# A change to a kernel

A Trainium2 kernel in raw Bass. Each change is traced through the code before it is run; then its result is given, and at the end why.

## The inputs

From the reference program:

~~~python
D_MODEL = 1024
BATCH = 1
SEQ = 256
DEPTH = 2
RMS_EPS = 1e-5
SSD_EXPAND = 2
SSD_INNER = SSD_EXPAND * D_MODEL
SSD_HEAD_DIM = 64
SSD_HEADS = SSD_INNER // SSD_HEAD_DIM
SSD_STATE = 128
SSD_GROUPS = 4
SSD_HPG = SSD_HEADS // SSD_GROUPS
SSD_CONV = 4
SSD_CHUNK = 128
SSD_CONV_CH = SSD_INNER + 2 * SSD_GROUPS * SSD_STATE
ATTN_HEAD_DIM = 128
ATTN_KV_HEADS = D_MODEL // ATTN_HEAD_DIM
ATTN_PATTERNS = ((128, 1), (512, 4), (2048, 16))
ATTN_N_PAT = len(ATTN_PATTERNS)
ATTN_Q_HEADS = ATTN_N_PAT * ATTN_KV_HEADS
ATTN_OUT = ATTN_KV_HEADS * ATTN_HEAD_DIM
ATTN_BLOCK = 128
ROPE_THETA = 500000.0
ROPE_DIM = ATTN_HEAD_DIM // 4
FFN_HIDDEN = -(-8 * D_MODEL // (3 * 256)) * 256
_SEGMENTS = (SSD_INNER, SSD_CONV_CH, SSD_HEADS, ATTN_Q_HEADS * ATTN_HEAD_DIM,
             ATTN_OUT, ATTN_OUT, D_MODEL, D_MODEL)
IN_SPLITS = tuple(int(s) for s in np.cumsum(_SEGMENTS)[:-1])
N_IN = int(sum(_SEGMENTS))
PLE_DIM = 256
MIX_WIDTH = D_MODEL
RET_HEAD_DIM = 128
def setup_inputs(seed=0):
    out = dict(first_inputs(seed))
    for name, value in second_inputs(seed + 1).items():
        if name != "x":
            out[name + "_2"] = value
    return out
def setup_inputs(seed=0):
    import zlib
    import numpy as np
    out = dict(_drawn_inputs(seed))
    spreads = {}
    factors = {'d_skip': 4.931,
     'ssd_norm': 2.779,
     'ret_norm_g_2': 5.82,
     'q_norm_g_2': 8.0,
     'k_norm_g_2': 8.0,
     'ple_norm_g_2': 4.488,
     'rel_bias_2': 6.977}
    for name, (base, spread) in spreads.items():
        noise = np.random.default_rng([zlib.crc32(name.encode()), seed]).standard_normal(out[name].shape)
        drawn = base * np.exp(spread * noise) if base else spread * noise
        out[name] = __import__('jax').numpy.asarray(drawn.astype(out[name].dtype))
    for name, factor in factors.items():
        out[name] = (out[name] * factor).astype(out[name].dtype)
    return out
~~~

## The kernel

This version passes the check below. Parts that the changes do not touch are left out, as marked.

~~~python
from contextlib import ExitStack
import numpy as np
import concourse.bass as bass
from concourse import mybir
F32 = mybir.dt.float32
F32R = mybir.dt.float32r
U16 = mybir.dt.uint16
ALU = mybir.AluOpType
ACT = mybir.ActivationFunctionType
AX = mybir.AxisListType
P = 128
D = 1024
# ... lines 13 to 30 left out
RING = 3
CH = 2048
# ... lines 33 to 84 left out
        self.sem, self.base, self.n = sem, 0, 0
# ... lines 86 to 93 left out
        self.sem, self.per = sem, per
    def at(self, layer, n):
        return layer * self.per + n
def bc(ap, *shape):
    return ap.to_broadcast([P, *shape])
def build(nc, stream, pars, const1, const2, onehot, relb, final_g, ple_g, w_x, out, rev):
    ctx = ExitStack()
    with ctx:
# ... lines 102 to 105 left out
        W = sb("w_raw", [P, RING, CH])
        WH = sb("w_high", [P, RING, CH], F32R)
        WL = sb("w_low", [P, RING, CH], F32R)
# ... lines 109 to 126 left out
        ps = ctx.enter_context(nc.psum_tensor("ps", [P, 8, 512], F32))
# ... lines 128 to 136 left out
        at = [0]
        def cut(n, start=None):
            if start is None:
                start, at[0] = at[0], at[0] + n
            return X[:, start:start + n]
        def early(name, part, tile, n, dt=F32):
            at_byte = b_at + (part * 24 + tile) * S * 4
            return nc.alloc_sbuf_tensor_at(name, [P, n], dt, offset=at_byte)
        xpad = early("xpad", 0, 8, 4 * (S + TAPS))[:, :].rearrange("p (j s) -> p j s", j=4)
        rinv_rows = early("rinv_rows", 0, 13, S)[:, :]
        xdt = early("xdt", 0, 16, T * 512)[:, :].rearrange("p (t n) -> p t n", t=T)
        conv = early("conv", 0, 20, 4 * S)[:, :].rearrange("p (j s) -> p j s", j=4)
        EM = [early(f"ssd_decay{i}", 1, 16 + 4 * i, HPG * P)[:, :].rearrange("p (e l) -> p e l", e=HPG)
              for i in range(2)]
        DR = [early(f"decay_rows{t}", 1, 8 + 4 * t, HPG * P, F32R) for t in range(T)]
        def words(name, at_col, shape):
            return nc.alloc_sbuf_tensor_at(name, [P, *shape], U16, offset=x_at + at_col * 4)
        BC0 = cut(2048)
        BC = BC0.rearrange("p (j s) -> p j s", j=8)
        gate_s = BC0.rearrange("p (t n) -> p t n", t=T)
        Y_AT = at[0]
# ... lines 158 to 163 stand in the diff
        xds = cut(512)
        yoff = cut(512)
        Q_AT = at[0]
        Q0 = cut(3072)
        qT = Q0.rearrange("p (g h s) -> p g h s", g=NPAT, h=4)
        sg = Q0[:, 0:1024].rearrange("p (i t n) -> p i t n", i=2, t=T)
        ac = Q0[:, 1024:2048].rearrange("p (i k t n) -> p i k t n", i=2, k=2, t=T)
        ac_words = [Q0[:, 1024 + i * 512:1536 + i * 512].bitcast(U16).rearrange("p (n h) -> p n h", h=2) for i in range(2)]
        act_half = [words(f"act_halves{i}", i * 512, [1024]) for i in range(2)]
        act_turn = [words(f"act_turned_halves{i}", 1024 + i * 512, [8, P]) for i in range(2)]
        actT = Q0[:, 2048:3072].rearrange("p (i n) -> p i n", i=2)
        actT_words = [Q0[:, 2048 + i * 512:2560 + i * 512].bitcast(U16).rearrange("p (n h) -> p n h", h=2) for i in range(2)]
        E_AT = at[0]
        E0 = cut(1536)
        dtT = E0[:, 1024:1280]
        cumT = nc.alloc_sbuf_tensor_at("cum_rows", [P, P], F32R, offset=x_at + (E_AT + 1024) * 4)
        cum_hl = nc.alloc_sbuf_tensor_at("cum_high_low", [P, T, GROUPS, 2, HPG], F32R, offset=x_at + (E_AT + 1280) * 4)
        sc1, sc0 = E0[:, 0:768], E0[:, 768:1152]
# ... lines 182 to 212 left out
        at[0] = 0
# ... lines 214 to 270 left out
        dtx, dta, dte, dtu, dtd, dtz, dtl = (tiny(T * HEADS) for _ in range(7))
# ... lines 272 to 285 left out
        head_ss = [tiny(T * 4) for _ in range(3)]
# ... lines 287 to 347 left out
        set_up = sem("set_up")
# ... lines 349 to 423 left out
        h_loaded = [sem(f"h_loaded{i}") for i in range(4)]
        late_loaded = sem("late_loaded")
        half_loaded = [sem(f"half_loaded{i}") for i in range(2)]
        half_high = sem("half_high")
        half_split = sem("half_split")
        masks_loaded = sem("masks_loaded")
        rev_stored = sem("rev_stored")
        stored = sem("stored")
        rev_loaded = sem("rev_loaded")
        ones_ready = sem("ones_ready")
        bias_loaded = sem("bias_loaded")
        vector_chain, scalar_chain = Chain(sem("vector_chain")), Chain(sem("scalar_chain"))
        block = ctx.enter_context(nc.Block())
        XT = (2, 5, 8, 11)
        ZT = (6, 9, 12, 14)
        QK = (("k0", 3, 1, 15), ("q0", 7, 1, 21), ("q2", 10, 1, 27), ("q4", 13, 1, 33),
              ("k1", 17, 1, 44), ("q1", 19, 0, 46), ("q3", 20, 2, 46), ("q5", 21, 1, 47))
        QK_SPLIT = (12, 20, 26, 32, 42, 44, 46, 47)
# ... lines 442 to 449 stand in the diff
        assert [TILES1.index(q[0]) for q in QK] == [q[1] for q in QK]
        assert all(TILES1[i] == f"x{g}" for g, i in enumerate(XT)) and all(TILES1[i] == f"z{g}" for g, i in enumerate(ZT))
        RET_SPLIT, RET_MERGE = (6, 8), (9, 11)
        def tok(t):
            return slice(t * P, (t + 1) * P)
        def four(ap):
            return ap.rearrange("p (j n) -> p j n", j=4)
        def words_of(ap):
# ... lines 458 to 463 stand in the diff
        def _(sp):
            def load_h(q):
                t, i = QUARTERS[q]
                sp.dma_start(h[:, t, half_of(i)], w_x[t * P:(t + 1) * P, half_of(i)]).then_inc(h_loaded[q], 16)
            def load_rows(l, g, t):
                if g == 0:
                    sp.wait_ge(rows_masked.sem, rows_masked.at(l, 1))
                    sp.wait_ge(cumt_out.sem, cumt_out.at(l, 1))
                else:
                    sp.wait_ge(row_ps.sem, row_ps.at(l, 2 * (g - 1) + t + 1))
                n = t * 2 * HEADS + g * 2 * HPG
                sp.dma_start(DR[t][0:2, :].bitcast(F32), cumT[n:n + 2 * HPG, :].bitcast(F32)).then_inc(rows_loaded[t].sem, 16)
            def turn_qk(l, c):
                for n, at_c in enumerate(QK_SPLIT):
                    m = QK_TURN[n]
                    if c == at_c + 3:
                        sp.wait_ge(words_split.sem, words_split.at(l, m + 1))
                        sp.dma_start_transpose(qk_turn[n].rearrange("p (m r) -> p m r", r=P), qk_half[n])\
                            .then_inc(words_turned[m % 3].sem, 16)
            def turn_x(l, c):
                for g, i in enumerate(XT):
                    m = X_TURN[g]
                    if c == 2 * i + 9:
                        sp.wait_ge(words_split.sem, words_split.at(l, m + 1))
                        sp.dma_start_transpose(x_back.rearrange("p (m r) -> p m r", r=P),
                                               x_half.rearrange("p h t j n -> p (h t j n)")).then_inc(words_turned[m % 3].sem, 16)
# ... lines 490 to 498 left out
            def turn_p(l, c):
                for n, s in enumerate(HEAD_AT[:7]):
                    if c == s + 6:
                        sp.wait_ge(p_split.sem, p_split.at(l, n + 1))
                        sp.dma_start_transpose(p_back[n // 4][:, :, :], p_half[n // 4][:, :, :].rearrange("p h k n -> p (h k n)"))\
                            .then_inc(p_turned.sem, 16)
            def load(idx, slot, block, off, n):
                sp.wait_ge(split_done, idx + 1)
                sp.dma_start(W[:, slot, 0:n], stream[bass.ds(block * P, P), off:off + n]).then_inc(w_loaded[slot], 16)
            def load_half(c, i, loaded):
                sp.dma_start(part_of(W, c, i), stream[c * P:(c + 1) * P, i * CH // 2:(i + 1) * CH // 2]).then_inc(loaded, 16)
            load_h(0)
            load_h(1)
            load_half(0, 0, half_loaded[0])
            load_half(0, 1, w_loaded[0])
            load_h(2)
            load_h(3)
            load_half(1, 0, half_loaded[1])
            load_half(1, 1, w_loaded[1])
# ... lines 518 to 526 stand in the diff
                    if l == 0 and c == 2:
                        sp.dma_start(con[:, K_TRI:N_CONST1], const1[:, K_TRI:N_CONST1]).then_inc(masks_loaded, 16)
                    for g, i in enumerate(XT):
                        for t in range(T):
                            if c == (13 if g == 0 else 2 * i + 6 + 2 * t):
                                load_rows(l, g, t)
                sp.wait_ge(ffn_weighted.sem, ffn_weighted.at(l, 4))
                sp.dma_start(par[:, :], pars[bass.ds((l + 1) * P, P), :]).then_inc(par_loaded, 16)
                for c in range(70, CHUNKS1 + 1):
                    k = c - DOWN_AT
                    if c < DOWN_AT:
                        load(l * CHUNKS1 + c, c % RING, l * BLOCKS1 + c, 0, CH)
                    elif c < FULL_AT:
                        load(l * CHUNKS1 + c, c % RING, l * BLOCKS1 + DOWN_AT + k // 2, k % 2 * D, D)
                    else:
                        load(l * CHUNKS1 + c, c % RING, l * BLOCKS1 + c - SINGLES // 2, 0, CH)
                    for j in range(NGU):
                        if c == GU_AT + 2 * j + 8:
                            sp.wait_ge(act_split.sem, act_split.at(l, j + 1))
# ... lines 546 to 551 left out
            for l in range(L):
                for c in range(l == 0, CHUNKS2):
                    k = l * CHUNKS2 + c
                    load(BASE2 + k, k % RING, L * BLOCKS1 + k, 0, CH)
                    for n in range(2):
                        if c == RET_SPLIT[n] + 3:
                            sp.wait_ge(ret_split.sem, ret_split.at(l, n + 1))
                            sp.dma_start_transpose(ret_back[n].rearrange("p (m r) -> p m r", r=P), ret_half[n])\
                                .then_inc(ret_turned[n].sem, 16)
                    if l + 1 < L and c == GATE_AT + 2:
                        sp.wait_ge(ret_weighted.sem, ret_weighted.at(l, T))
                        sp.dma_start(par[:, :], pars[bass.ds((l + L + 1) * P, P), :]).then_inc(par_loaded, 16)
            for q, (t, i) in enumerate(QUARTERS):
                sp.wait_ge(out_ready, q + 1)
                sp.dma_start(out[t * P:(t + 1) * P, half_of(i)], h[:, t, half_of(i)]).then_inc(stored, 16)
            sp.wait_ge(par_loaded, 2 * L * 16)
            sp.wait_ge(stored, 4 * 16)
        @block.tensor
        def _(pe):
            def products(o, hi, lo, whi, wlo, start, stop, **kw):
                nc.tensor.matmul(o, hi, whi, start=start, stop=False, **kw)
                nc.tensor.matmul(o, hi, wlo, start=False, stop=False, **kw)
# ... lines 574 to 580 stand in the diff
                    pe.wait_ge(start_h.sem, start_h.at(l - 1, q + 1))
                else:
                    pe.wait_ge(h_loaded[q], 16)
                if q >= 2:
                    pe.wait_ge(start_weighted.sem, start_weighted.at(l, q - 1))
                for j in range(4):
                    last = turn(ps[:, 4 + q % 2, tok(j)], h[:, t, tok(4 * i + j)])
                last.then_inc(start_cols.sem, 1)
            def merged_turn(l, q):
                t, i = QUARTERS[q]
                pe.wait_ge(merged_rows.sem, merged_rows.at(l, q + 1))
                for j in range(4):
                    last = turn(ps[:, 4 + q, tok(j)], rows[:, t, tok(4 * i + j)])
                last.then_inc(merged_cols.sem, 1)
            def ffn_turn(l, q):
                t, i = QUARTERS[q]
                pe.wait_ge(ffn_h.sem, ffn_h.at(l, q + 1))
                pe.wait_ge(merged_ready.sem, merged_ready.at(l, q + 1))
# ... lines 599 to 725 left out
            def by_rows(parts, banks, hi, lo, first, last_k, wait_for, between=None, t0_done=None):
                for t in range(T):
                    for slot, ks in parts:
                        wait_for(t, ks)
                        for half in range(2):
                            for kk, k in enumerate(ks):
                                w = slice(kk * D + half * 512, kk * D + half * 512 + 512)
                                last = products(ps[:, banks[2 * t + half], :], hi[:, k, tok(t)], lo[:, k, tok(t)],
                                                WH[:, slot, w], WL[:, slot, w], k == first, k == last_k)
                    if t == 0 and t0_done is not None and ks[-1] == last_k:
# ... lines 736 to 739 left out
            def by_quarters(parts, banks, hi, lo, last_k, wait_for, quarter_done, turned):
                for q, (t, half) in enumerate(QUARTERS):
                    for slot, ks in parts:
                        if half == 0:
                            wait_for(t, ks)
                        for kk, k in enumerate(ks):
                            w = slice(kk * D + half * 512, kk * D + half * 512 + 512)
                            last = products(ps[:, banks[2 * t + half], :], hi[:, k, tok(t)], lo[:, k, tok(t)],
                                            WH[:, slot, w], WL[:, slot, w], False, k == last_k)
                        if q == 3:
                            last.then_inc(products_done, 1)
                    if q < 3:
                        last.then_inc(quarter_done.sem, 1)
                    if q in (1, 2):
                        turned(q - 1)
            def tiles_of(c):
                if c < ATT_AT:
                    return 2 * (c - SSD_AT), 2 * (c - SSD_AT) + 1
                if c < OUT_AT:
                    return 16 + 2 * (c - ATT_AT), 17 + 2 * (c - ATT_AT)
                if c < GU_AT:
                    return 2 * (c - OUT_AT), 2 * (c - OUT_AT) + 1
                if c < FULL_AT:
                    return (c - DOWN_AT,)
                return SINGLES + 2 * (c - FULL_AT), SINGLES + 2 * (c - FULL_AT) + 1
            def chunk(l, c):
                slot = c % RING
                if c + 1 in PAIRED1:
                    return
                parts = [(x % RING, tiles_of(x)) for x in ((c - 1, c) if c in PAIRED1 else (c,))] if c >= SSD_AT else None
# ... lines 770 to 776 stand in the diff
                        if TILES1[i - 2][0] in "xBC":
                            pe.wait_ge(xbc_out.sem, xbc_out.at(l, VEC_TILE[i - 2]))
                        else:
                            pe.wait_ge(tile_out.sem, tile_out.at(l, ACT_TILE[i - 2]))
                    if c == 0:
                        pe.wait_ge(start_ready.sem, start_ready.at(l, 2))
                    if c == 1:
# ... lines 784 to 792 stand in the diff
                            if c < 2 and l == 0 and ks[0] == 2 and j == 0:
                                pe.wait_ge(split_done, c + 1 + RING)
                            if c == 0 and l and j == 1:
                                start_turn(l, 3)
                            for k in ks:
                                w = slice(k * W_COLS + j * P, k * W_COLS + (j + 1) * P)
                                kk = 4 * half + k
                                o = ps[:, b + j // 2, (j % 2) * S:(j % 2 + 1) * S]
                                first = kk == 0 and j % 2 == 0
                                nc.tensor.matmul(o, WH[:, slot, w], uH[:, kk, :], start=first, stop=False, skip_group_check=True)
                                nc.tensor.matmul(o, WH[:, slot, w], uL[:, kk, :], start=False, stop=False, skip_group_check=True)
                                last = nc.tensor.matmul(o, WL[:, slot, w], uH[:, kk, :], start=False, stop=kk == KD - 1,
                                                        skip_group_check=True)
                    else:
                        for t in range(T):
                            for k in range(4):
                                w = slice(k * W_COLS, (k + 1) * W_COLS)
                                kk = 4 * half + k
                                last = products(ps[:, b + t, :], uH[:, kk, tok(t)], uL[:, kk, tok(t)], WH[:, slot, w],
                                                WL[:, slot, w], kk == 0, kk == KD - 1)
                elif c < ATT_AT:
                    def wait_for(t, ks):
                        if ks[0] == 0:
                            pe.wait_ge(tile_out.sem, tile_out.at(l, ACT_TILE[-1] - 1 + t))
                        pe.wait_ge(y_ready.sem, y_ready.at(l, 2 * (ks[0] // 4) + t + 1))
                    by_rows(parts, (0, 1, 2, 3), bH, bL, 0, 15, wait_for, t0_done=t0_done)
                elif c < OUT_AT:
                    def wait_for(t, ks):
                        if ks[0] == 16:
                            pe.wait_ge(ssd_gated.sem, ssd_gated.at(l, t + 1))
                        pe.wait_ge(o_ready.sem, o_ready.at(l, ks[1] - 15))
# ... lines 824 to 827 left out
                elif c < GU_AT:
                    def wait_for(t, ks):
                        pe.wait_ge(merged_ready.sem, merged_ready.at(l, 2 * (ks[0] // 4) + t + 1))
# ... lines 831 to 835 left out
                elif c < DOWN_AT:
# ... lines 837 to 840 left out
                    for t in range(T):
                        if c in (GU_AT, GU_AT + 1):
                            pe.wait_ge(ffn_ready.sem, ffn_ready.at(l, 2 * half + t + 1))
                        if c == GU_AT and t == 1:
                            ffn_turn(l, 3)
                        for k in range(4):
                            w = slice(k * W_COLS, (k + 1) * W_COLS)
                            kk = 4 * half + k
                            last = products(ps[:, b + t, :], uH[:, kk, tok(t)], uL[:, kk, tok(t)], WH[:, slot, w],
                                            WL[:, slot, w], kk == 0, kk == KD - 1)
                else:
                    def wait_for(t, ks):
                        if c == DOWN_AT and t == 1:
                            pe.wait_ge(act_rows.sem, act_rows.at(l, NGU - 1))
                        pe.wait_ge(act_ready.sem, act_ready.at(l, ks[-1] // 2 + 1))
                    if c in PAIRED1:
                        by_quarters(parts, (6, 7, 2, 3), bH, bL, KF - 1, wait_for, down_done, lambda q: start_turn(l + 1, q))
                    else:
# ... lines 859 to 866 stand in the diff
                    chunk(l, c)
            def heads_to_cols(o, src):
                for hh in range(4):
                    for t in range(T):
                        last = turn(ps[:, o + hh // 2, (hh % 2) * S + t * P:(hh % 2) * S + (t + 1) * P], src[:, t, tok(hh)])
                return last
            def ret_turn(l):
                pe.wait_ge(mpt_out.sem, mpt_out.at(l, 1))
                for t in range(T):
                    pe.wait_ge(merged_rows.sem, merged_rows.at(L + l, t + 1))
                    for j in range(4):
                        last = turn(ps[:, 4 + t, tok(j)], rows2[:, t, tok(j)])
                    last.then_inc(merged_cols.sem, 1)
            def mem_turn(l):
                for t in range(T):
                    pe.wait_ge(merged_rows.sem, merged_rows.at(L + l, T + t + 1))
                    for j in range(4):
                        last = turn(ps[:, 4 + t, tok(j)], rows2[:, t, tok(4 + j)])
# ... lines 885 to 958 left out
            def chunk2(l, c):
# ... lines 960 to 966 left out
                if c == PLE_AT:
                    pe.wait_ge(ple_split.sem, ple_split.at(l, 1))
                    for t in range(T):
                        pe.wait_ge(tile2_out.sem, tile2_out.at(l, 5 + t))
                        for half in range(2):
                            for k in range(2):
                                w = slice(k * D + half * 512, k * D + half * 512 + 512)
                                last = products(ps[:, 2 * t + half, :], bH[:, k, tok(t)], bL[:, k, tok(t)], WH[:, slot, w],
                                                WL[:, slot, w], k == 0, k == 1)
                        last.then_inc(*((ple_done.sem, 1) if t == 0 else (products_done, 1)))
                elif c < OUT2_AT:
# ... lines 978 to 981 left out
                    for t in range(T):
# ... lines 983 to 990 left out
                        for k in range(4):
                            w = slice(k * W_COLS, (k + 1) * W_COLS)
                            kk = 4 * half + k
                            last = products(ps[:, b + t, :], uH[:, kk, tok(t)], uL[:, kk, tok(t)], WH[:, slot, w],
                                            WL[:, slot, w], kk == 0, kk == KD - 1)
                    last.then_inc(products_done, 1)
                elif c < GATE_AT:
                    def wait_for(t, ks):
                        if ks[0] == 0:
                            pe.wait_ge(tile2_out.sem, tile2_out.at(l, NT2 - 1 + t))
                        if ks[0] < 4:
# ... lines 1002 to 1009 left out
                else:
                    def wait_for(t, ks):
                        pe.wait_ge(ffn_ready.sem, ffn_ready.at(L + l, 2 * (ks[0] // 4) + t + 1))
# ... lines 1013 to 1023 left out
        def _(act):
# ... lines 1025 to 1027 left out
            def split_high(l, c):
                n = D if DOWN_AT <= c < FULL_AT else CH
                act.wait_ge(w_loaded[c % RING], (l * (CHUNKS1 // RING) + c // RING + 1) * 16)
                act.wait_ge(products_done, l * CHUNKS1 + c + 1)
                nc.scalar.activation(WH[:, c % RING, 0:n], W[:, c % RING, 0:n], ACT.Copy).then_inc(high_ready, 1)
# ... lines 1033 to 1036 left out
            def high(q, src):
                t, i = QUARTERS[q]
                return nc.scalar.activation(uH[:, 4 * i:4 * i + 4, tok(t)], four(src), ACT.Copy)
            def start_to_high(l, q):
                act.wait_ge(start_weighted.sem, start_weighted.at(l, q + 1))
                high(q, colsF[:, q, :]).then_inc(start_high.sem, 1)
            def ffn_to_high(l, q):
                act.wait_ge(ffn_weighted.sem, ffn_weighted.at(l, q + 1))
                high(q, colsF[:, q, :]).then_inc(ffn_high.sem, 1)
            act.dma_start(con[:, 0:K_TRI], const1[:, 0:K_TRI]).then_inc(late_loaded, 16)
            act.wait_ge(set_up, 1)
            for l in range(L):
                chain.start(l * SCH1)
                nc.scalar.activation(spare[:, 0:1], spare[:, 1:2], ACT.Copy)
                if l:
                    split_high(l, 0)
                    start_to_high(l, 0)
                    act.wait_ge(start_h.sem, start_h.at(l - 1, 2))
                    squared(0)
                    squared(1)
                    start_to_high(l, 1)
                    split_high(l, 1)
                    start_to_high(l, 2)
                else:
# ... lines 1061 to 1067 stand in the diff
                    squared(1)
                    start_to_high(l, 2)
                    act.wait_ge(half_loaded[1], 16)
                    nc.scalar.activation(part_of(WH, 1, 0), part_of(W, 1, 0), ACT.Copy).then_inc(half_high, 1)
                start_to_high(l, 3)
                if l == 0:
                    act.wait_ge(w_loaded[1], 16)
                    nc.scalar.activation(part_of(WH, 1, 1), part_of(W, 1, 1), ACT.Copy).then_inc(high_ready, 1)
                if l:
                    act.wait_ge(start_h.sem, start_h.at(l - 1, 4))
                squared(2)
                squared(3).then_inc(start_squared.sem, 1)
                split_high(l, 2)
                act.wait_ge(start_sum.sem, start_sum.at(l, 1))
                nc.scalar.activation(ssum, ssum, ACT.Sqrt, bias=eps1, scale=1.0 / D).then_inc(start_root.sem, 1)
                split_high(l, 3)
                act.wait_ge(step_ps.sem, step_ps.at(l, 1))
                nc.scalar.activation(dtT[0:2 * HEADS, :], ps[0:2 * HEADS, 4, 0:S], ACT.Copy).then_inc(dtt_out.sem, 1)
                act.wait_ge(step_ps.sem, step_ps.at(l, 2))
                nc.scalar.activation(rinv_rows, ps[:, 5, 0:S], ACT.Copy).then_inc(rinv_out.sem, 1)
                for c in range(4, CHUNKS1):
# ... lines 1089 to 1154 left out
                    if c == 10:
                        act.wait_ge(step_ps.sem, step_ps.at(l, 5))
                        nc.scalar.activation(cumT[:, :], ps[:, 5, 0:P], ACT.Copy).then_inc(cumt_out.sem, 1)
                    if c == 10:
                        act.wait_ge(bc_ps.sem, bc_ps.at(l, 1))
                        nc.scalar.activation(btok, four(ps[:, 4, :]), ACT.Copy).then_inc(btok_out.sem, 1)
                    for n in range(8):
                        if c == QK_MERGE[n]:
# ... lines 1163 to 1170 left out
                            for t in range(T):
                                ins = nc.scalar.activation(
                                    o[:, :, tok(t)].bitcast(U16).rearrange("p j (r h) -> p h j r", h=2),
                                    qk_turn[n].rearrange("p (h t j r) -> p h t j r", h=2, t=T, j=4)[:, :, t], ACT.Copy)
                            ins.then_inc(qk_out.sem, 1)
                    for g, i in enumerate(XT):
# ... lines 1177 to 1186 left out
                        if c == 2 * i + 10:
# ... lines 1188 to 1190 left out
                            nc.scalar.activation(state, ps[:, 5, :], ACT.Copy).then_inc(state_out.sem, 1)
# ... lines 1192 to 1202 left out
                        if c == 2 * i + Y_HIGH[g]:
# ... lines 1204 to 1209 left out
                    for n in range(8):
                        if c == O_AT[n]:
                            act.wait_ge(o_ps.sem, o_ps.at(l, n + 1))
                            nc.scalar.activation(bH[:, 16 + n, :], ps[:, O_BANK[n], 0:S], ACT.Copy).then_inc(o_high.sem, 1)
# ... lines 1214 to 1219 left out
                    if c == HEAD_AT[7] + 4:
                        act.wait_ge(pt_ps.sem, pt_ps.at(l, 1))
                        act.wait_ge(o_ps.sem, o_ps.at(l, 7))
                        nc.scalar.activation(pT, ps[:, 7, 0:S + P], ACT.Copy).then_inc(pt_out.sem, 1)
# ... lines 1224 to 1243 left out
                    for j in range(NGU):
# ... lines 1245 to 1254 left out
                        if c == GU_AT + 2 * j + 7:
# ... lines 1256 to 1258 left out
                            nc.scalar.activation(actT_words[j % 2].rearrange("p n h -> p h n"),
                                                 act_turn[j % 2][:, :, :].rearrange("p (h m) n -> p h (m n)", h=2), ACT.Copy)\
                                .then_inc(act_whole.sem, 1)
                        if c == GU_AT + 2 * j + 8:
                            act.wait_ge(act_whole.sem, act_whole.at(l, j + 1))
                            nc.scalar.activation(bH[:, 2 * j:2 * j + 2, :], actT[:, j % 2, :].rearrange("p (i s) -> p i s", i=2),
                                                 ACT.Copy).then_inc(act_high.sem, 1)
                assert chain.n == SCH1, chain.n
            chain.start(L * SCH1)
            def split2_high(l, c):
# ... lines 1269 to 1271 left out
                nc.scalar.activation(WH[:, n % RING, :], W[:, n % RING, :], ACT.Copy).then_inc(high_ready, 1)
# ... lines 1273 to 1319 left out
            def emb_to_rows(l, t):
# ... lines 1321 to 1325 left out
                nc.scalar.activation(emb[:, t, :], ps[:, 2 * t:2 * t + 2, :].rearrange("p b n -> p (b n)"), ACT.Copy)\
                    .then_inc(emb_out.sem, 1)
            for l in range(L):
# ... lines 1329 to 1350 left out
                for c in range(2, CHUNKS2):
# ... lines 1352 to 1357 left out
                    if c == 18:
                        act.wait_ge(mix_ps.sem, mix_ps.at(l, 5))
                        nc.scalar.activation(mpT0, four(ps[:, 5, :]), ACT.Copy)
                        nc.scalar.activation(mpT1, ps[:, 6:8, :].rearrange("p b (j s) -> p (b j) s", j=2), ACT.Copy).then_inc(mpt_out.sem, 1)
                        for t in range(T):
                            act.wait_ge(ret_weighted.sem, ret_weighted.at(l, t + 1))
                            nc.scalar.activation(uH[:, 0:4, tok(t)], four(cols2[:, 2 + t, :]), ACT.Copy).then_inc(merged_high.sem, 1)
# ... lines 1365 to 1381 left out
                    if c == 5 and l == 0:
                        act.wait_ge(rev_ps, 1)
                        for b in range(2):
                            ins = nc.scalar.activation(rev_rows[:, 2 * b:2 * b + 2, :], ps[:, 4 + 2 * b:6 + 2 * b, 0:REV], ACT.Copy)
# ... lines 1386 to 1391 left out
                    for n in range(2):
                        if c == RET_MERGE[n]:
                            act.wait_ge(ret_turned[n].sem, ret_turned[n].at(l, 16))
                            for t in range(T):
                                ins = nc.scalar.activation(
                                    (rkT, rqT)[n][:, :, tok(t)].bitcast(U16).rearrange("p j (r h) -> p h j r", h=2),
                                    ret_back[n].rearrange("p (h t j r) -> p h t j r", h=2, t=T, j=4)[:, :, t], ACT.Copy)
                            ins.then_inc(ret_t_out.sem, 1)
                    if c == 10:
                        act.wait_ge(mix_ps.sem, mix_ps.at(l, 1))
                        nc.scalar.activation(kvs, four(ps[:, 4, :]), ACT.Copy).then_inc(kv_out.sem, 1)
# ... lines 1403 to 1419 left out
                    if c == 20:
                        for t in range(T):
                            act.wait_ge(merged_cols.sem, merged_cols.at(L + l, T + t + 1))
                            nc.scalar.activation(uH[:, 4:8, tok(t)], four(ps[:, 4 + t, :]), ACT.Copy).then_inc(merged_high.sem, 1)
# ... lines 1424 to 1447 left out
        def _(pool):
            pool.wait_ge(late_loaded, 16)
# ... lines 1450 to 1453 left out
            for l in range(L):
                pool.wait_ge(step_ps.sem, step_ps.at(l, 1))
                pool.wait_ge(set_up, 1)
# ... lines 1457 to 1480 left out
                def merge_x(g):
                    m = X_TURN[g]
                    pool.wait_ge(words_turned[m % 3].sem, words_turned[m % 3].at(l, 16 * (m // 3 + 1)))
                    if g:
                        pool.wait_ge(yd_ps.sem, yd_ps.at(l, 2 * g))
                    nc.gpsimd.tensor_copy(words_of(xdt).rearrange("p n h -> p h n"),
                                          x_back.rearrange("p (h m) -> p h m", h=2)).then_inc(x_whole.sem, 1)
# ... lines 1488 to 1490 left out
                        m = QK_TURN[2]
                        pool.wait_ge(words_turned[m % 3].sem, words_turned[m % 3].at(l, 16 * (m // 3 + 1)))
                    nc.gpsimd.tensor_copy(y_half[g].rearrange("p (h n) -> p h n", h=2),
                                          words_of(Y[g % 2]).rearrange("p n h -> p h n")).then_inc(words_split.sem, 1)
                def merge_y(g):
                    m = Y_TURN[g]
                    pool.wait_ge(words_turned[m % 3].sem, words_turned[m % 3].at(l, 16 * (m // 3 + 1)))
                    nc.gpsimd.tensor_copy(words_of(Y[g % 2]).rearrange("p n h -> p h n"),
                                          y_back[g].rearrange("p (h m) -> p h m", h=2)).then_inc(y_whole.sem, 1)
                def split_qk(n):
                    pool.wait_ge(roped.sem, roped.at(l, n + 1))
                    if n == 3:
                        pool.wait_ge(qk_out.sem, qk_out.at(l, 3))
                    if n == 4:
                        pool.wait_ge(state_out.sem, state_out.at(l, GROUPS))
                    if n >= 6:
                        pool.wait_ge(qk_out.sem, qk_out.at(l, n - 1))
                    nc.gpsimd.tensor_copy(qk_half[n].rearrange("p (h n) -> p h n", h=2),
# ... lines 1509 to 1517 stand in the diff
                        split_qk(g)
                split_y(3)
                merge_y(3)
                lay_apart(0)
                put_together(0)
                lay_apart(1)
                split_qk(4)
                for n in (5, 6):
                    put_together(n - 4)
                    lay_apart(n - 3)
                    split_qk(n)
                put_together(3)
                split_qk(7)
                for n in range(4, 7):
                    lay_apart(n)
                    put_together(n)
                for j in range(NGU):
                    pool.wait_ge(act_rows.sem, act_rows.at(l, j + 1))
# ... lines 1536 to 1553 left out
        def _(dve):
            chain = vector_chain
            def tt(o, a, b, op):
                return nc.vector.tensor_tensor(out=o, in0=a, in1=b, op=op)
            def split_low(l, c):
                n = D if DOWN_AT <= c < FULL_AT else CH
                dve.wait_ge(high_ready, l * CHUNKS1 + c + 1)
                tt(WL[:, c % RING, 0:n], W[:, c % RING, 0:n], WH[:, c % RING, 0:n].bitcast(F32), ALU.subtract).then_inc(split_done, 1)
# ... lines 1562 to 1575 left out
            def low(q, src):
                t, i = QUARTERS[q]
                u = uH[:, 4 * i:4 * i + 4, tok(t)].bitcast(F32)
                return tt(uL[:, 4 * i:4 * i + 4, tok(t)], four(src), u, ALU.subtract)
# ... lines 1580 to 1609 left out
            def convolve(l, n, part):
# ... lines 1611 to 1613 left out
                if part == 0:
                    dve.wait_ge(products_done, l * CHUNKS1 + 2 * i + 2 + RING)
                    if n == 0:
                        dve.wait_ge(rinv_out.sem, rinv_out.at(l, 1))
                        nc.vector.memset(xpad[:, :, 0:TAPS - 1], 0.0)
                    else:
                        dve.wait_ge(conv_done.sem, conv_done.at(l, n))
                    tt(xpad[:, :, TAPS - 1:TAPS - 1 + S], ps[:, b:b + 2, :].rearrange("p b (j s) -> p (b j) s", j=2),
                       bc(rinv_rows.unsqueeze(1), 4, S), ALU.mult).then_inc(xbc_out.sem, 1)
                    dve.wait_ge(xbc_out.sem, xbc_out.at(l, n + 1))
                if part == 1:
                    dve.wait_ge(conv_first.sem, conv_first.at(l, n + 1))
                    for k in range(TAPS - 2, -1, -1):
                        for j in range(4):
                            w = C_CW + TAPS * (j0 + j) + k
                            ins = nc.vector.scalar_tensor_tensor(out=conv[:, j, :], in0=xpad[:, j, k:k + S],
                                                                 scalar=par[:, w:w + 1], in1=conv[:, j, :],
                                                                 op0=ALU.mult, op1=ALU.add)
# ... lines 1632 to 1637 stand in the diff
            nc.vector.memset(never, NEG)
            nc.vector.memset(mneg, 0.0).then_inc(set_up, 1)
            for l in range(L):
                chain.start(l * VCH1)
                if l:
                    split_low(l, 0)
                    start_add(l, 0)
                    dve.wait_ge(par_loaded, (l + 1) * 16)
                    start_weigh(l, 0)
                    start_add(l, 1)
                    start_low(l, 0)
                    start_weigh(l, 1)
                    start_add(l, 2)
                    start_low(l, 1)
                    start_add(l, 3)
                    start_weigh(l, 2)
                    start_weigh(l, 3)
                    start_low(l, 2)
                    split_low(l, 1)
                    start_low(l, 3)
                else:
                    dve.wait_ge(late_loaded, 16)
                    start_weigh(l, 0)
# ... lines 1661 to 1674 stand in the diff
                    tt(part_of(WL, 1, 1), part_of(W, 1, 1), part_of(WH, 1, 1).bitcast(F32), ALU.subtract).then_inc(split_done, 1)
                    dve.wait_ge(par_loaded, 16)
                dve.wait_ge(start_squared.sem, start_squared.at(l, 1))
                tt(ssum, squares4[:, 0:2], squares4[:, 2:4], ALU.add).then_inc(start_sum.sem, 1)
                chain.then(dve, nc.vector.tensor_copy(dtw[:, :, 0, :], dt_weights))
                tt(dtw[:, :, 1, :], dt_weights, dtw[:, :, 0, :].bitcast(F32), ALU.subtract).then_inc(dtw_ready.sem, 1)
                split_low(l, 2)
                dve.wait_ge(start_root.sem, start_root.at(l, 1))
                nc.vector.reciprocal(rinv_in, ssum).then_inc(start_rinv.sem, 1)
                split_low(l, 3)
                dve.wait_ge(masks_loaded, 16)
                def two(a):
                    return a.rearrange("p (t n) -> p t n", t=T)
                for c in range(4, CHUNKS1):
                    for g, i in enumerate(XT):
                        y = Y[g % 2]
                        if c == 2 * i + 11:
                            dve.wait_ge(yd_ps.sem, yd_ps.at(l, 2 * g + 1))
# ... lines 1693 to 1712 left out
                    for n, s in enumerate(HEAD_AT):
                        if c == O_AT[n]:
                            dve.wait_ge(o_high.sem, o_high.at(l, n + 1))
                            tt(bL[:, 16 + n, :], ps[:, O_BANK[n], 0:S], bH[:, 16 + n, :].bitcast(F32), ALU.subtract).then_inc(o_ready.sem, 1)
# ... lines 1717 to 1732 left out
                    if c == 7:
# ... lines 1734 to 1741 left out
                        tt(adt_l[:, :], adt, adt_h[:, :].bitcast(F32), ALU.subtract).then_inc(adt_ready.sem, 1)
                    if c == 9:
# ... lines 1744 to 1748 left out
                        tt(cum_hl[:, :, :, 1, :], cums, cum_hl[:, :, :, 0, :].bitcast(F32), ALU.subtract)\
# ... lines 1750 to 1755 left out
                    for g, i in enumerate(XT):
# ... lines 1757 to 1766 left out
                        if c == 2 * i + X_AT:
# ... lines 1768 to 1797 left out
                    for g, i in enumerate(XT):
                        if c == 2 * i + Y_LOW[g]:
                            dve.wait_ge(y_high.sem, y_high.at(l, g + 1))
                            for j in range(4):
                                jj = 4 * g + j
                                ins = nc.vector.scalar_tensor_tensor(
                                    out=bL[:, jj, :].rearrange("p (t n) -> p t n", t=T), in0=Y[g % 2][:, :, tok(j)],
                                    scalar=par[:, C_SN + jj:C_SN + jj + 1],
                                    in1=bH[:, jj, :].bitcast(F32).rearrange("p (t n) -> p t n", t=T), op0=ALU.mult, op1=ALU.subtract)
                            ins.then_inc(y_ready.sem, 2)
                    for n, (name, i, e, _) in enumerate(QK):
# ... lines 1809 to 1823 left out
                    for n, s in enumerate(HEAD_AT):
                        if c == s + 2:
                            dve.wait_ge(set_up, 1)
# ... lines 1827 to 1874 left out
                    for j in range(NGU):
# ... lines 1876 to 1884 left out
                        if c == GU_AT + 2 * j + 8:
                            dve.wait_ge(act_high.sem, act_high.at(l, j + 1))
                            tt(bL[:, 2 * j:2 * j + 2, :], actT[:, j % 2, :].rearrange("p (i s) -> p i s", i=2),
                               bH[:, 2 * j:2 * j + 2, :].bitcast(F32), ALU.subtract).then_inc(act_ready.sem, 1)
# ... lines 1889 to 1894 left out
            def split2_low(l, c):
                n = l * CHUNKS2 + c
                dve.wait_ge(high_ready, BASE2 + n + 1)
                tt(WL[:, n % RING, :], W[:, n % RING, :], WH[:, n % RING, :].bitcast(F32), ALU.subtract).then_inc(split_done, 1)
# ... lines 1899 to 1937 left out
            for l in range(L):
# ... lines 1939 to 1954 left out
                for c in range(2, CHUNKS2):
                    if c == 16:
                        dve.wait_ge(bias_loaded, 16)
                        dve.wait_ge(set_up, 1)
# ... lines 1959 to 1973 left out
                    if c == 18:
# ... lines 1975 to 1978 left out
                        for t in range(T):
                            dve.wait_ge(merged_high.sem, merged_high.at(L + l, t + 1))
                            tt(uL[:, 0:4, tok(t)], four(cols2[:, 2 + t, :]), uH[:, 0:4, tok(t)].bitcast(F32), ALU.subtract)\
# ... lines 1982 to 2005 left out
                    if c == 3:
                        pt = par[:, C_PT:C_PT + 2 * S].rearrange("p (k s) -> p k s", k=2)
                        chain.then(dve, nc.vector.tensor_copy(bH[:, 0:2, :], pt))
                        tt(bL[:, 0:2, :], pt, bH[:, 0:2, :].bitcast(F32), ALU.subtract).then_inc(ple_split.sem, 1)
# ... lines 2010 to 2061 left out
                    if c == 20:
                        for t in range(T):
                            dve.wait_ge(merged_high.sem, merged_high.at(L + l, T + t + 1))
                            tt(uL[:, 4:8, tok(t)], four(ps[:, 4 + t, :]), uH[:, 4:8, tok(t)].bitcast(F32), ALU.subtract)\
# ... lines 2066 to 2129 left out
def by_tile(w, start):
    t = w[:, start:start + 512].reshape(2, 4, P, 512)
    return t.transpose(0, 2, 1, 3).reshape(2, P, CH)
def by_rows(w):
    return w.reshape(-1, 2, P, D).transpose(0, 2, 1, 3).reshape(-1, P, CH)
def by_pairs(w):
    t = w.reshape(2, 4, P, 2, NGU, 256).transpose(4, 0, 2, 1, 3, 5)
    return t.reshape(2 * NGU, P, CH)
def columns(v):
    return v.reshape(-1, P).T
def lay_out(a):
# ... lines 2141 to 2174 left out
    return {
        "stream": np.concatenate(first + second).reshape(-1, CH),
# ... lines 2177 to 2194 left out
~~~

## The check

Each version is built for the chip and then run in the instruction-level simulator with its race detector on. The run must end, and the outputs must be finite and agree with the reference within bounds. A version can fail by a data race, a semaphore race, a deadlock, NaN or inf, wrong values, a read of memory that it has not written, or a refusal by the build. The simulator fills memory that was never written with NaN and refuses most reads of bytes that still belong to an earlier tile. The race detector takes semaphore waits and drains, with what follows from them, as order. Queue order serves between TensorE's matmuls and transposes, except in the row-tile case below; on another engine it does not order a compute instruction's write after an earlier compute instruction's read, whatever the distance. It also counts as data races, when nothing orders them, two engines on one PSUM bank and 32-partition quadrant, reads included; two matmuls from different row tiles of one tiling mode into one bank and quadrant; and two Pool instructions in which different Q7 cores both read or both write the same 16 partitions, the cores being counted from each operand's start partition. A wait on an engine's compute instruction covers its earlier compute instructions. Most reads of SBUF or PSUM bytes last written under another tensor's name are refused, padding included.

## Change 1, to the kernel above

~~~diff
--- before.py
+++ after.py
@@ -158,6 +158,7 @@
         Y0 = cut(2048)
         Y = [Y0[:, i * 1024:(i + 1) * 1024].rearrange("p (t n) -> p t n", t=T) for i in range(2)]
         gate_a = Y0.rearrange("p (t n) -> p t n", t=T)
+        idle_in = Y0[:, 0:P]
         BTOK_AT = at[0]
         btok = cut(512).rearrange("p (g n) -> p g n", g=GROUPS)
         state = cut(512)
@@ -442,8 +443,8 @@
         X_TURN, QK_TURN, Y_TURN = (0, 2, 5, 8), (1, 4, 7, 10, 12, 13, 14, 15), (3, 6, 9, 11)
         QK_MERGE = (14, 24, 31, 34, 46, 47, 48, 49)
         CONV_AT = 4
-        X_AT = 8
-        Y_HIGH, Y_LOW = (17, 17, 17, 16), (19, 19, 19, 16)
+        X_AT = 7
+        Y_HIGH, Y_LOW = (17, 17, 17, 16), (18, 18, 18, 16)
         HEAD_AT = (36, 38, 40, 42, 48, 50, 52, 54)
         O_AT = tuple(s + 6 - (s == 54) for s in HEAD_AT)
         O_BANK = (7, 7, 7, 7, 7, 7, 4, 6)
@@ -458,6 +459,8 @@
             return ap.rearrange("p t n -> p (t n)").bitcast(U16).rearrange("p (n h) -> p n h", h=2)
         def half_of(i):
             return slice(i * 512, (i + 1) * 512)
+        def quarter_of(w, i):
+            return w[:, 0, i * CH // 4:(i + 1) * CH // 4]
         def part_of(w, c, i):
             return w[:, c, i * CH // 2:(i + 1) * CH // 2]
         @block.sync
@@ -518,9 +521,9 @@
             sp.dma_start(par[:, :], pars[0:P, :]).then_inc(par_loaded, 16)
             for l in range(L):
                 for c in range(1, 70):
+                    turn_x(l, c)
                     if l or c > 1:
                         load(l * CHUNKS1 + c, c % RING, l * BLOCKS1 + c, 0, CH)
-                    turn_x(l, c)
                     turn_qk(l, c)
                     turn_y(l, c)
                     turn_p(l, c)
@@ -574,7 +577,6 @@
                 return nc.tensor.matmul(o, lo, whi, start=False, stop=stop, **kw)
             def turn(o, i):
                 return nc.tensor.transpose(o, i, ident)
-            pe.wait_ge(late_loaded, 16)
             def start_turn(l, q):
                 t, i = QUARTERS[q]
                 if l:
@@ -770,7 +772,7 @@
                 if l or c > 1:
                     pe.wait_ge(split_done, l * CHUNKS1 + c + 1 + RING)
                 else:
-                    pe.wait_ge(half_split, c + 1)
+                    pe.wait_ge(half_split, 2 * c + 1)
                 if c < SSD_AT:
                     i, half = c // 2, c % 2
                     if i >= 2 and half == 0:
@@ -784,9 +786,10 @@
                         pe.wait_ge(start_ready.sem, start_ready.at(l, 4))
                     b = 2 * (i % 2)
                     if TILES1[i][0] in "xBC":
-                        for j, ks in ([(j, (2 * i, 2 * i + 1)) for i in range(2) for j in range(4)] if l == 0 and c < 2 else
+                        for j, ks in ([(j, ks) for ks in (((0,), (1,), (2, 3)) if c == 0 else ((0, 1), (2, 3))) for j in range(4)] if l == 0 and c < 2 else
                                       [(j, range(4)) for j in range(4)]):
-                            if c == 0 and l == 0 and ks[0] == 0 and j == 2:
+                            if c == 0 and l == 0 and ks[0] == 1 and j == 0:
+                                pe.wait_ge(half_split, 2)
                                 start_turn(l, 2)
                             if c == 0 and l == 0 and ks[0] == 2 and j == 0:
                                 start_turn(l, 3)
@@ -859,8 +862,19 @@
                         by_rows(parts, (6, 7, 2, 3), bH, bL, 0, KF - 1, wait_for)
                 if c < SSD_AT or GU_AT <= c < DOWN_AT:
                     last.then_inc(products_done, 1)
+            def keep_busy(n):
+                for _ in range(n):
+                    nc.tensor.matmul(ps[:, 7, 0:P], idle_in, idle_in, start=True, stop=True)
+            pe.wait_ge(set_up, 1)
+            keep_busy(6)
+            pe.wait_ge(late_loaded, 16)
             start_turn(0, 0)
             start_turn(0, 1)
+            keep_busy(5)
+            pe.wait_ge(start_high.sem, start_high.at(0, 1))
+            keep_busy(3)
+            pe.wait_ge(half_high, 1)
+            keep_busy(2)
             for l in range(L):
                 for c in range(CHUNKS1):
                     before(l, c)
@@ -1061,7 +1075,8 @@
                     start_to_high(l, 0)
                     start_to_high(l, 1)
                     act.wait_ge(half_loaded[0], 16)
-                    nc.scalar.activation(part_of(WH, 0, 0), part_of(W, 0, 0), ACT.Copy).then_inc(half_high, 1)
+                    for i in range(2):
+                        nc.scalar.activation(quarter_of(WH, i), quarter_of(W, i), ACT.Copy).then_inc(half_high, 1)
                     act.wait_ge(w_loaded[0], 16)
                     nc.scalar.activation(part_of(WH, 0, 1), part_of(W, 0, 1), ACT.Copy).then_inc(high_ready, 1)
                     squared(0)
@@ -1509,9 +1524,9 @@
                                           words_of(ev[QK[n][2]]).rearrange("p n h -> p h n")).then_inc(words_split.sem, 1)
                 for g in range(GROUPS):
                     split_x(g)
+                    merge_x(g)
                     if g == 0:
                         split_qk(0)
-                    merge_x(g)
                     if g:
                         split_y(g - 1)
                         merge_y(g - 1)
@@ -1632,6 +1647,7 @@
                         if k:
                             chain.then(dve, ins)
                     ins.then_inc(conv_done.sem, 1)
+            nc.vector.memset(idle_in, 0.0)
             nc.vector.memset(eps2, EPS2).then_inc(split_done, RING)
             nc.vector.memset(eps1, EPS1).then_inc(products_done, RING)
             nc.vector.memset(spare, 0.0)
@@ -1661,14 +1677,15 @@
                     start_weigh(l, 1)
                     start_low(l, 0)
                     start_low(l, 1)
-                    dve.wait_ge(half_high, 1)
-                    tt(part_of(WL, 0, 0), part_of(W, 0, 0), part_of(WH, 0, 0).bitcast(F32), ALU.subtract).then_inc(half_split, 1)
+                    for i in range(2):
+                        dve.wait_ge(half_high, i + 1)
+                        tt(quarter_of(WL, i), quarter_of(W, i), quarter_of(WH, i).bitcast(F32), ALU.subtract).then_inc(half_split, 1)
                     dve.wait_ge(high_ready, 1)
                     tt(part_of(WL, 0, 1), part_of(W, 0, 1), part_of(WH, 0, 1).bitcast(F32), ALU.subtract).then_inc(split_done, 1)
                     start_weigh(l, 2)
                     start_weigh(l, 3)
                     start_low(l, 2)
-                    dve.wait_ge(half_high, 2)
+                    dve.wait_ge(half_high, 3)
                     tt(part_of(WL, 1, 0), part_of(W, 1, 0), part_of(WH, 1, 0).bitcast(F32), ALU.subtract).then_inc(half_split, 1)
                     start_low(l, 3)
                     dve.wait_ge(high_ready, 2)
~~~

### Trace

1. Hunks in diff order.
- `idle_in = Y0[:, 0:P]`: a 128-column view in X.
- `X_AT` 8 to 7; `Y_LOW` 19 to 18 for groups 0 to 2.
- `quarter_of`: 512 columns of slot 0.
- sync: `turn_x` moves ahead of `load`.
- PE: the `late_loaded` wait moves down.
- `half_split` wait becomes `2 * c + 1`.
- chunk 0 order becomes ks (0,), (1,), (2, 3), with a wait for 2 and `start_turn(l, 2)` at ks[0] == 1.
- `keep_busy`: matmuls into bank 7, columns 0:128, after waits on `set_up`, `start_high` and `half_high`.
- ACT: chunk 0's first half is copied as two quarters.
- Pool: `merge_x(0)` now precedes `split_qk(0)`.
- DVE: a memset of `idle_in`, two quarter splits, and `half_high` waits 1, 2, 3.

2. Are the `idle_in` bytes written before PE reads them? The DVE memset comes before `nc.vector.memset(mneg, 0.0).then_inc(set_up, 1)`. PE runs `pe.wait_ge(set_up, 1)` before `keep_busy(6)`, and that wait covers the earlier DVE memset. Writer and reader both use a view of `Y0`, so the name agrees.

3. Is the matmul legal? Stationary and moving operands are each [128, 128] in SBUF. X is viewed elsewhere as plain fp32 and bitcast to U16. The output is 128 fp32 columns of one bank, 512 bytes. `start=True, stop=True` closes each group. The repeated writes are on the TensorE queue alone and use the full array, with no row tiles.

4. Does bank 7 meet another engine? At layer 0's start `start_turn` writes `ps[:, 4 + q % 2, ...]`, banks 4 and 5, and chunk 0 writes banks 0 and 1. Printed users of bank 7 (among them `pT`, `O_BANK`, the `(6, 7, 2, 3)` products) come after PE semaphores raised much later. The body of `squared` is left out, so whether it puts a result in PSUM cannot be settled. ACT may run `squared(0)` beside `keep_busy(2)`.

5. Who overwrites `Y0` while `keep_busy` reads it? In layer 0, DVE handles Y no earlier than c == 2*2+7 = 11, behind `convolve`'s `dve.wait_ge(products_done, ...)`, a PE increment issued after all idle matmuls. The `products_done` wait orders it. The early writers are `start_weigh` into `colsF` and the output of `squared`. Where `colsF` lies is left out, so an overlap is neither shown nor excluded.

6. Quarter counts. ACT raises `half_high` to 1 (columns 0:512), 2 (512:1024), then 3 (chunk 1's first half). DVE waits 1, 2, 3 before the matching subtracts. DVE raises `half_split` to 1, 2, 3. PE at c=0 waits 2*0+1 = 1, then 2 before k=1; at c=1 it waits 2*1+1 = 3. Each semaphore has one incrementing engine, in order, and no old value remains in a printed wait.

7. Does k match its quarter? k=0 reads columns 0:512 and k=1 reads 512:1024, with W_COLS 512 from 4*W_COLS = CH. ks (2, 3) still waits `split_done` for 0+1+3 = 4, raised by the second-half subtract. For c=1 the `else` pair ((0, 1), (2, 3)) applies, so its (2, 3) wait for 5 still fires.

8. Does the new order break accumulation? For k=0, j=0 starts bank 0 and clears its bits, and j=1 (start False) overwrites the other 256 columns. j=2 starts bank 1, and j=3 follows. k=1 then adds for all j with no further start. The clear comes only once per bank, before any sum it could hurt. All eight kk over both chunks are covered, with stop at kk == 7.

9. Could the first PE waits close a cycle? `start_turn(0, 0)` and `(0, 1)` need h and `ident`; `pe.wait_ge(late_loaded, 16)` stands before them. `start_high` 1 needs `start_weighted` 1, which needs the first turn, already issued. `half_high` 1 comes after `start_to_high(l, 1)`, which needs the second turn, also issued. Nothing there needs chunk 0.

10. `start_turn(l, 2)` now follows the wait for `half_split` 2. DVE reaches that before `start_weigh(l, 2)`, so no loop forms. The turn waits `start_weighted` 1 for bank 4, and `start_turn(l, 3)` waits 2 for bank 5. Both are done by DVE before its quarter splits. Chunk 0's second-half split needs no later turn.

11. Slot 0 reuse: `load(3)` waits `split_done` 4, which covers both quarter subtracts on DVE and, through the `half_high` waits, ACT's reads. ACT rewrites WH slot 0 for chunk 3 after `products_done` 4, which is raised by chunk 0's last matmul. Ordered.

12. Pool order. The split increments are x0=1, qk0=2, x1=3, y0=4, qk1=5, x2=6, y1=7, qk2=8, x3=9, y2=10, qk3=11, y3=12. These equal the TURN entries plus one. Moving `merge_x(0)`, which increments `x_whole`, leaves them unchanged. `merge_x(0)` waits `words_turned[0]` 16, from `turn_x` at c=13, which needs only `words_split` 1. `turn_qk` comes at c=15, so no cycle arises.

13. `x_back` reuse: the x1 transpose waits `words_split` 3, a Pool increment after `merge_x(0)`, so its read is finished. An overlap of `qk_half[0]` with `x_back` would be a new write after read on Pool, but the placement is left out. In the old order that write could already meet the arriving transpose, which makes such an overlap unlikely.

14. Sync order with X_AT 7. For g=0, `turn_x` at c=13 follows `load(12)`, which needs the split of chunk 9; DVE reaches c=11 having made splits up to 10. If the X step waits for the merged x, it is served: `merge_x(0)` no longer sits behind `split_qk(0)`, whose `roped` may come only near DVE c=12. For g=1, 2, 3, DVE is at 17, 23, 29 and `turn_x` follows loads 18, 24, 30, needing splits 15, 21, 27. Each is already made. Pool's earlier `split_qk` needs `roped` from around 12, 20, 26, also earlier.

15. `load_rows` before those turns: g=1, t=1 at c=18 waits `row_ps` 2, work of group 0. The printed lines show nothing tying it to DVE past 17. Group 0's rows load at c=13, after `turn_x`, and the turn does not need them. The X body and PE's place for it are left out, so a dependency on PE beyond chunk 2i+6 cannot be excluded.

16. `Y_LOW` 18: DVE at c=22, 28, 34 waits `y_high`, made by ACT at 21, 27, 33. ACT can reach c with loads that need splits up to c-3. No cycle. Y[g%2] is rewritten only at 2(i+6)+11 = 2i+23, after this read. `bL` readers wait `y_ready`.

17. Weighing. Counts, waits and accumulation agree, and no printed line gives a failure. The riskiest new access is the PE read of `idle_in` with the write to bank 7: the read is closed by `pe.wait_ge(set_up, 1)`, and later `Y0` writes by the `products_done` wait in `convolve`. The remaining doubt is a race with the unseen `squared` or `colsF` placement, then a deadlock in the unseen X step. The forecast is a pass.

Verdict before the run: it passes the check (chance of passing: 77 in 100).

### Result

The version passed the check. It also gave the right result on a Trainium2 chip.

## Why change 1 passed

A near version deadlocked:

~~~text
DeadlockException: Deadlock detected!
simulate(): machine quiescent with 12 timeline(s) still parked — deadlock:
  Core 0: PL waits for DVE, DVE waits for PL.
  Core 0: PL is stuck at I-10773 (TensorCopy, kernel.py:1523): roped (Sem185) is 0 and must be >= 1. DVE I-11234 (TensorTensor, kernel.py:1572) would add 1, but comes 14 instructions after I-11217, where DVE is stuck; 15 more instructions would add to it.
  Core 0: DVE is stuck at I-11217 (EventSemaphore, just before kernel.py:1572): x_whole (Sem119) is 0 and must be >= 1. PL I-10775 (TensorCopy, kernel.py:1501) would add 1, but comes 1 instruction after I-10773, where PL is stuck; 7 more instructions would add to it.
[cut]
~~~

From that version to this one:

~~~diff
--- before.py
+++ after.py
@@ -1525,7 +1525,7 @@
                 for g in range(GROUPS):
                     split_x(g)
+                    merge_x(g)
                     if g == 0:
                         split_qk(0)
-                    merge_x(g)
                     if g:
                         split_y(g - 1)
~~~

The easiest place to break is group 0's X step. `X_AT = 7` brings DVE's step at `c == 2 * i + X_AT` from c = 12 to c = 11. The near version shows that DVE waits there for `x_whole` 1, at a point 14 instructions before the TensorTensor that would raise `roped` to 1.

On Pool, `split_qk(0)` opens with `pool.wait_ge(roped.sem, roped.at(l, n + 1))`, and `merge_x(0)` raises `x_whole`. With `split_qk(0)` first, Pool parks on `roped` 1 with `x_whole`'s add one instruction behind it, and DVE parks on `x_whole`. Those are the two waits in the message. Here `merge_x(g)` directly follows `split_x(g)`, so group 0's X merge needs no `roped`; each later one stands behind `split_qk(g - 1)`, which waits for `roped` g.

The transpose feeding it, at c = 13, waits only for `words_split` 1, raised by `split_x(0)`, and now stands before `load(13)`. The `words_split` sequence is unchanged, since `merge_x` adds to `x_whole` alone. The rule is that of the message: a wait at the head of an in-order queue blocks later increments. The old Pool order was likely safe with `X_AT = 8` because `roped` 1 was issued before c = 12; those lines are left out.

The trace in hindsight. The forecast was right. Step 14 decided it: the merged x "no longer sits behind `split_qk(0)`". Step 12 supports it with correct counts.

False: step 16, "Y[g%2] is rewritten only at 2(i+6)+11 = 2i+23". Pool's `merge_y(g)` also writes `words_of(Y[g % 2])`, and groups 2 and 3 have no group g+2.

Steps 4, 5, 13, 14 and 15 rested partly on left-out lines: `squared`, `colsF`, the place of `qk_half[0]`, DVE's split positions and `roped` "only near DVE c=12", and the X body. The pass settles for the checker the doubts over a race on bank 7 or `idle_in`, the `x_back` overlap and a deadlock in the X step.

To carry over. When a consumer's wait is moved earlier in one in-order queue, check that the producer's queue has no wait ahead of the needed increment that the consumer's queue satisfies only later.
